# A change to a kernel

A Trainium2 kernel in raw Bass. Each change is traced through the code before it is run; then its result is given, and at the end why.

## The inputs

From the reference program:

~~~python
D_MODEL = 1024
BATCH = 1
SEQ = 1024
DEPTH = 1
PLE_DIM = 256
GDN_HEADS = 4
GDN_HEAD_DIM = 128
GDN_WIDTH = GDN_HEADS * GDN_HEAD_DIM
GDN_CONV = 4
GDN_CHUNK = 64
SB_HEADS = 8
SB_HEAD_DIM = 64
SB_WIDTH = SB_HEADS * SB_HEAD_DIM
SB_BLOCK = 128
D_MIX = GDN_WIDTH + SB_WIDTH
IN_COLS = 4 * GDN_WIDTH + 2 * GDN_HEADS + 3 * SB_WIDTH
N_GROUPS = 8
EXPERTS_PER_GROUP = 8
N_EXPERTS = N_GROUPS * EXPERTS_PER_GROUP
TOP_K = 2
D_EXPERT = D_MODEL // 4
MOE_BLOCK = 128
EPS = 1e-6
kernel_name = 'hybrid_gdn_stickbreak_hmoe_block'
_drawn_inputs = setup_inputs
def setup_inputs(seed: int = 0) -> dict:
    key = jax.random.key(seed)
    ks = jax.random.split(key, 22)
    f32 = jnp.float32
    def normal(k, shape, scale):
        return jax.random.normal(k, shape, f32) * scale
    def gain(k, shape):
        return 1.0 + 0.02 * jax.random.normal(k, shape, f32)
    return {
        'x': normal(ks[0], (BATCH, SEQ, D_MODEL), 1.0),
        'p': normal(ks[1], (DEPTH, BATCH, SEQ, PLE_DIM), 1.0),
        'ln_mix': gain(ks[2], (DEPTH, D_MODEL)),
        'w_in': normal(ks[3], (DEPTH, D_MODEL, IN_COLS), D_MODEL ** -0.5),
        'conv_w': normal(ks[4], (DEPTH, GDN_CONV, 3 * GDN_WIDTH), GDN_CONV ** -0.5),
        'a_log': jnp.log(jax.random.uniform(ks[5], (DEPTH, GDN_HEADS), f32, 1.0, 16.0)),
        'dt_bias': normal(ks[6], (DEPTH, GDN_HEADS), 0.1),
        'gdn_norm_w': gain(ks[7], (DEPTH, GDN_HEAD_DIM)),
        'sb_norm_w': gain(ks[8], (DEPTH, SB_HEAD_DIM)),
        'w_out': normal(ks[9], (DEPTH, D_MIX, D_MODEL), D_MIX ** -0.5),
        'ln_moe': gain(ks[10], (DEPTH, D_MODEL)),
        'w_router_group': normal(ks[11], (DEPTH, D_MODEL, N_GROUPS), D_MODEL ** -0.5),
        'b_router_group': normal(ks[12], (DEPTH, N_GROUPS), 0.01),
        'w_router_expert': normal(ks[13], (DEPTH, D_MODEL, N_EXPERTS), D_MODEL ** -0.5),
        'b_router_expert': normal(ks[14], (DEPTH, N_EXPERTS), 0.01),
        'w_expert_gate': normal(ks[15], (DEPTH, N_EXPERTS, D_MODEL, D_EXPERT), D_MODEL ** -0.5),
        'w_expert_up': normal(ks[16], (DEPTH, N_EXPERTS, D_MODEL, D_EXPERT), D_MODEL ** -0.5),
        'w_expert_down': normal(ks[17], (DEPTH, N_EXPERTS, D_EXPERT, D_MODEL), D_EXPERT ** -0.5),
        'ln_ple': gain(ks[18], (DEPTH, D_MODEL)),
        'w_ple_gate': normal(ks[19], (DEPTH, D_MODEL, D_MODEL), D_MODEL ** -0.5),
        'w_ple_proj': normal(ks[20], (DEPTH, PLE_DIM, D_MODEL), PLE_DIM ** -0.5),
        'ln_final': gain(ks[21], (D_MODEL,)),
    }
def setup_inputs(seed=0):
    import zlib
    import numpy as np
    out = dict(_drawn_inputs(seed))
    spreads = {}
    factors = {'a_log': 5.089,
     'dt_bias': 8.0,
     'gdn_norm_w': 5.471,
     'sb_norm_w': 3.176,
     'ln_moe': 3.077,
     'b_router_group': 6.598,
     'b_router_expert': 6.183,
     'ln_ple': 8.0,
     'ln_final': 2.748}
    for name, (base, spread) in spreads.items():
        noise = np.random.default_rng([zlib.crc32(name.encode()), seed]).standard_normal(out[name].shape)
        drawn = base * np.exp(spread * noise) if base else spread * noise
        out[name] = jnp.asarray(drawn.astype(out[name].dtype))
    for name, factor in factors.items():
        out[name] = (out[name] * factor).astype(out[name].dtype)
    return out
~~~

## The kernel

This version passes the check below. Parts that the changes do not touch are left out, as marked.

~~~python
import numpy as np
import concourse.bass as bass
from concourse import mybir
from contextlib import ExitStack
F32 = mybir.dt.float32
BF16 = mybir.dt.bfloat16
I32 = mybir.dt.int32
U32 = mybir.dt.uint32
ALU = mybir.AluOpType
ACT = mybir.ActivationFunctionType
AX = mybir.AxisListType
ds = bass.ds
P = 128
# ... lines 14 to 44 left out
def stage_front(nc, A, S):
# ... lines 46 to 51 left out
    qk_flat = S["qk_st"][:].rearrange("p s a t -> p (s a t)")
# ... lines 53 to 59 left out
    with ExitStack() as ctx:
        sb = lambda n, s, d=F32: ctx.enter_context(nc.sbuf_tensor(n, s, d))
        pb = lambda n, s, d=F32: ctx.enter_context(nc.psum_tensor(n, s, d))
        sems = []
        def sem(n):
            sems.append(nc.alloc_semaphore(n))
            return sems[-1]
# ... lines 67 to 112 left out
        const_in, nh_done, ss_done, ms_done, rs_done, xn_done, tr_done, hT_done, taps_tr, taps_ok = (sem(n) for n in (
            "const_in", "nh_done", "ss_done", "ms_done", "rs_done", "xn_done", "tr_done", "hT_done", "taps_tr", "taps_ok"))
# ... lines 115 to 129 left out
        with nc.Block() as block:
            @block.sync
            def _(sp):
# ... lines 133 to 138 left out
                def store_blocks(c0, c1):
                    for b in range(NBLK):
                        d = slice(b * BS, (b + 1) * BS)
                        sp.dma_start(lb_d[c0 * GH:c1 * GH, b].rearrange("n j i -> j n i"),
                                     decay_kk[d, c0 * GH:c1 * GH, d]).then_inc(lb_st, 16)
# ... lines 144 to 204 left out
                for i in range(2):
                    sp.dma_start(S["gst"][:, i], qkv_d.rearrange("(n p) t -> p n t", p=P)[:, :, i * P:(i + 1) * P]).then_inc(S["chunk_in"][i], 16)
                    sp.dma_start(S["qk_st"][:, i], sqk_d.rearrange("(a g p) t -> p a g t", a=2, p=P)[:, :, i, :]).then_inc(S["head_in"][i], 16)
# ... lines 208 to 212 left out
            def _(pe):
                def transposes(t):
# ... lines 215 to 219 left out
                    last.then_inc(tr_done, 1)
# ... lines 221 to 237 left out
                def token_rows(m, t, bank, c0, n):
                    if m >= 2:
                        pe.wait_ge(tok_read, m - 1)
                    for k in range(KT):
                        last = pe.matmul(psk[:, bank, 0:n], hT[:, k, t * P:(t + 1) * P], w_tok[:, k, c0:c0 + n],
# ... lines 243 to 357 left out
            def _(dve):
# ... lines 359 to 364 left out
                for t in range(NT + 1):
                    if t < NT:
                        dve.wait_ge(rs_done, t + 1)
                        if t >= 2:
                            dve.wait_ge(tr_done, t - 1)
                        dve.tensor_scalar(xn[t % 2], x_sb[:, t, :], rsx[:, t:t + 1], None, ALU.mult).then_inc(xn_done, 1)
                    if t >= 1:
                        dve.wait_ge(tr_done, t)
# ... lines 373 to 437 left out
                    hs = slice(c * GH, (c + 1) * GH)
                    row = lambda n: row_b[:, s, n, :].rearrange("p (h i) -> p h i", h=GH)
                    b3 = lambda v: v[:, hs].unsqueeze(2).to_broadcast([P, GH, P])
                    dve.wait_ge(row_in[s], 16 * (c // 2 + 1))
                    if c >= 2:
                        dve.wait_ge(mat_done, c - 1)
                    dve.tensor_tensor(dec[:, s], row(0), b3(cols[:, 0, :]), ALU.subtract).then_inc(diff_step, 1)
                    dve.wait_ge(diff_step, c + 1)
                    dve.tensor_scalar(dec[:, s], dec[:, s], 0.0, None, ALU.min).then_inc(diff_done, 1)
                    dve.wait_ge(exp_done, c + 1)
                    dve.tensor_tensor(dec[:, s], dec[:, s], b3(r_k), ALU.mult).then_inc(dk_done, 1)
                    dve.wait_ge(dk_done, c + 1)
                    dve.tensor_tensor(decay_qk[:, hs], dec[:, s], row(1), ALU.mult)
                    dve.tensor_tensor(decay_kk[:, hs], dec[:, s], row(2), ALU.mult).then_inc(mat_done, 1)
                    if c >= 2:
                        triangle(c - 2)
                triangle(NT - 2)
                triangle(NT - 1)
                dve.memset(u_sb[:, 0, 0:BS * BS], 0.0).then_inc(inv_step, 1)
                dve.wait_ge(inv_step, 1)
                dve.memset(u_sb[:, 0, 0:BS * BS:BS + 1], 1.0).then_inc(inv_step, 1)
                dve.wait_ge(lb_in, 16)
                for j in range(BS - 1):
                    m, n = BS - 1 - j, j + 1
                    o = outer[:, 0:m * n].rearrange("p (i c) -> p i c", i=m)
                    dve.wait_ge(inv_step, 2 + 2 * j)
                    dve.tensor_tensor(o, l_blk[:, j, j + 1:].unsqueeze(2).to_broadcast([P, m, n]),
                                      x_blk[:, j, 0:n].unsqueeze(1).to_broadcast([P, m, n]), ALU.mult).then_inc(inv_step, 1)
                    dve.wait_ge(inv_step, 3 + 2 * j)
                    dve.tensor_tensor(x_blk[:, j + 1:, 0:n], x_blk[:, j + 1:, 0:n], o, ALU.add).then_inc(
                        inv_step if j < BS - 2 else inv_done, 1)
            @block.gpsimd
            def _(pool):
                pool.memset(neghalf[:], -0.5).then_inc(nh_done, 1)
                pool.wait_ge(nh_done, 1)
                for t in range(NT):
                    pool.wait_ge(ss_done, t + 1)
                    pool.tensor_scalar(rsx[:, t:t + 1], ssx[:, t:t + 1], 1.0 / D, EPS, ALU.mult, ALU.add).then_inc(ms_done, 1)
                    pool.wait_ge(ms_done, t + 1)
                    pool.tensor_tensor(rsx[:, t:t + 1], rsx[:, t:t + 1], neghalf[:], ALU.pow).then_inc(rs_done, 1)
                for c in range(NT):
                    hs = slice(c * GH, (c + 1) * GH)
                    pool.wait_ge(mat_done, c + 1)
                    pool.affine_select(out=decay_qk[:, hs], in_=decay_qk[:, hs], compare_op=ALU.is_ge, fill=0.0, base=0,
                                       pattern=[[0, GH], [1, P]], channel_multiplier=-1)
                    pool.affine_select(out=decay_kk[:, hs], in_=decay_kk[:, hs], compare_op=ALU.is_gt, fill=0.0, base=0,
                                       pattern=[[0, GH], [1, P]], channel_multiplier=-1).then_inc(sel_done, 1)
        nc.clear_and_free_semaphores(sems)
        nc.all_engine_barrier()
ROUNDS = ((0, 2, 6, 7), (1, 3, 4, 5))
STRIPS = [[(t, n, c0, min(c0 + 512, (t + 1) * P), e) for n, t in enumerate(ts) for c0 in ((512, 0) if t >= 4 else (0,)) for e in range(2)]
          for ts in ROUNDS]
NS = len(STRIPS[0])
def stage_mixers(nc, A, S):
    ident, masks, dmask = S["ident"], S["masks"], S["dmask"]
    decay_qk, decay_kk = S["decay_qk"], S["decay_kk"]
    beta, col_kd, col_last, coef, col_q = S["beta"], S["col_kd"], S["col_last"], S["coef"], S["col_q"]
    w_o, nw, w_r, b_r, ln_row, z_sb = S["wide"], S["nw"], S["w_r"], S["b_r"], S["ln_row"], S["z_sb"]
    z_in, wo_in, nw_in, wo_ok, small_in = S["z_in"], S["wo_in"], S["nw_in"], S["wo_ok"], S["small_in"]
    v_sb, mx, x_diag = S["v_sb"], S["mx"], S["x_diag"]
    gst, qk_st = S["gst"], S["qk_st"]
    chunk_in, head_in, mask_in, dmask_in = S["chunk_in"], S["head_in"], S["mask_in"], S["dmask_in"]
    z_v = S["z_d"].rearrange("(t p) n -> p t n", p=P)
    qkv_v = S["qkv_d"].rearrange("(n p) t -> p n t", p=P)
    sqk_v = S["sqk_d"].rearrange("(a g p) t -> p a g t", a=2, p=P)
    assert len(STRIPS[1]) == NS and SH == NT and 2 * SD == P
    G = NT * NS
    at = lambda g: STRIPS[g // NS % 2][g % NS]
    with ExitStack() as ctx:
        sb = lambda n, s, d=F32: ctx.enter_context(nc.sbuf_tensor(n, s, d))
        pb = lambda n, s, d=F32: ctx.enter_context(nc.psum_tensor(n, s, d))
        sem = lambda n: ctx.enter_context(nc.semaphore(n))
        X, XT, Y = (sb(n, [P, GH, P]) for n in ("X", "XT", "Y"))
        QKT, vb, kd, R, VN = (sb(n, [P, GH, P]) for n in ("QKT", "vb", "kd", "Rr", "VN"))
        St, Sg = sb("St", [P, GH, P]), sb("Sg", [P, GH, P])
        nsq = sb("nsq", [P, GW])
        nss = sb("nss", [P, GH])
        nhalf = sb("nhalf", [P, GH])
        rem = sb("rem", [P, 2, 512])
        brk = sb("brk", [P, 2, 512])
# ... lines 518 to 524 stand in the diff
        OB = pb("OB", [P, 4, P])
        setup, past_ok = sem("m_setup"), sem("past_ok")
        qk_done, vt_done, kt_done, xt_done, XT_ok = (sem(n) for n in ("qk_done", "vt_done", "kt_done", "xt_done", "XT_ok"))
        y_done, z_done, ks_done, vn_done, o_done, ds_done = (sem(n) for n in ("y_done", "z_done", "ks_done", "vn_done", "o_done", "ds_done"))
        QKT_ok, vb_ok, kd_ok, X_ok, R_ok, Sg_ok, S_ok = (sem(n) for n in (
# ... lines 530 to 537 stand in the diff
            return [p for n, p in enumerate(pieces) if n * 2 * NS // len(pieces) == pos]
        def reach(e, s, n):
            if n > 0:
                e.wait_ge(s, n)
        with nc.Block() as block:
            @block.sync
            def _(sp):
                def load_z(t):
                    sp.dma_start(z_sb[:, t % 2], z_v[:, t, :]).then_inc(z_in[t % 2], 16)
                load_z(0)
                load_z(1)
                sp.dma_start(nw[:, 0:1], A["gdn_norm_w"][0].rearrange("(p a) -> p a", a=1)).then_inc(nw_in, 16)
                for r in range(P // SD):
                    sp.dma_start(nw[r * SD:(r + 1) * SD, 1:2], A["sb_norm_w"][0].rearrange("(p a) -> p a", a=1)).then_inc(nw_in, 16)
                sp.dma_start(w_o[:], A["w_out"][0].rearrange("(k p) c -> p k c", p=P)).then_inc(wo_in, 16)
                sp.dma_start(w_r[:, :, 0:NG], A["w_router_group"][0].rearrange("(p k) c -> p k c", k=KT)).then_inc(small_in, 16)
                sp.dma_start(w_r[:, :, NG:NG + NE], A["w_router_expert"][0].rearrange("(p k) c -> p k c", k=KT)).then_inc(small_in, 16)
                sp.dma_start(b_r[:, 0:NG], A["b_router_group"][0:1, :].to_broadcast([P, NG])).then_inc(small_in, 16)
                sp.dma_start(b_r[:, NG:NG + NE], A["b_router_expert"][0:1, :].to_broadcast([P, NE])).then_inc(small_in, 16)
                sp.dma_start(ln_row[:], A["ln_moe"][0:1, :].to_broadcast([P, D])).then_inc(small_in, 16)
                for i in range(NT - 2):
                    sp.wait_ge(S_ok, i + 1)
                    sp.dma_start(gst[:, i % 2], qkv_v[:, :, (i + 2) * P:(i + 3) * P]).then_inc(chunk_in[i % 2], 16)
                    if i % 2 and i // 2 + 2 < NT // 2:
                        sp.wait_ge(log_done, (i + 1) * NS)
                        sp.dma_start(qk_st[:, i // 2 % 2], sqk_v[:, :, i // 2 + 2, :]).then_inc(head_in[i // 2 % 2], 16)
                    sp.wait_ge(nm_ok, i + 1)
                    load_z(i + 2)
            @block.tensor
            def _(pe):
                def logits(g):
                    t, n, c0, c1, e = at(g)
                    i = g // NS
                    g2 = i // 2
                    if g % (2 * NS) == 0:
                        pe.wait_ge(head_in[g2 % 2], 16 * (g2 // 2 + 1))
                    if e == 0:
# ... lines 575 to 581 stand in the diff
                    reach(pe, ev_done, g - 1)
                    for b in range((c1 - c0) // P):
                        last = pe.transpose(TB[e][:, b * P:(b + 1) * P], wt[:, g % 3, b * P:(b + 1) * P], ident[:])
                    last.then_inc(tr_done, 1)
                def weighted(g):
                    t, n, c0, c1, e = at(g)
                    if g % NS == 0:
                        reach(pe, at_done, g // NS)
                    pe.wait_ge(ev_done, g + 1)
                    m = (c1 - c0) // P
                    h = g // (2 * NS) * 2 + e
                    for b in range(m):
                        last = pe.matmul(OB[:, n, e * SD:(e + 1) * SD], wT[:, e, b * P:(b + 1) * P], v_sb[:, c0 // P + b, h * SD:(h + 1) * SD],
                                         start=g % NS == 0 and b == 0, stop=g % NS == NS - 1 and b == m - 1)
                    last.then_inc(pv_done, 1)
                def delta(piece, i):
                    s = i % 2
                    q, k, v = gst[:, s, 0:GH], gst[:, s, GH:2 * GH], gst[:, s, 2 * GH:3 * GH]
                    if piece == "xq":
                        pe.wait_ge(chunk_in[s], 16 * (i // 2 + 1))
                        reach(pe, O_ok, i)
                        for h in range(GH):
                            last = pe.transpose(GC[:, h, :], X[:, h, :], ident[:])
                        last.then_inc(xt_done, 1)
                        for h in range(GH):
                            last = pe.matmul(GB[:, h, :], k[:, h, :], q[:, h, :], start=True, stop=True)
                        last.then_inc(qk_done, 1)
                    elif piece == "vt_kt":
                        for h in range(GH):
                            last = pe.transpose(GC[:, h, :], v[:, h, :], ident[:])
                        last.then_inc(vt_done, 1)
                        for h in range(GH):
                            last = pe.transpose(GA[:, h, :], k[:, h, :], ident[:])
                        last.then_inc(kt_done, 1)
                    elif piece[0] == "y":
                        n = int(piece[1])
                        if n == 1:
                            reach(pe, S_ok, i)
                            pe.wait_ge(init_ok, i + 1)
                        else:
                            pe.wait_ge(vb_ok, i + 1)
                            pe.wait_ge(kd_ok, i + 1)
                            pe.wait_ge(X_ok, i * LV + 1)
                        for h in range(GH):
                            last = pe.matmul(GA[:, h, :], decay_kk[:, i * GH + h, :], X[:, h, :], start=True, stop=True)
                        last.then_inc(y_done, 1)
                        if n > 1:
                            for h in range(GH):
                                last = pe.transpose(GC[:, h, :], X[:, h, :], ident[:])
                            last.then_inc(xt_done, 1)
                    elif piece[0] == "z":
                        n = int(piece[1])
                        pe.wait_ge(Y_ok, i * LV + n)
                        pe.wait_ge(XT_ok, i * LV + n)
                        if n == 1:
                            pe.wait_ge(QKT_ok, i + 1)
                        for h in range(GH):
                            if n == 1:
                                last = pe.matmul(GB[:, h, :], XT[:, h, :], Y[:, h, :], start=True, stop=True)
                            else:
                                last = pe.matmul(GC[:, h, :], Y[:, h, :], XT[:, h, :], start=True, stop=True)
                        last.then_inc(z_done, 1)
                    elif piece == "ks":
                        for h in range(GH):
                            last = pe.matmul(GA[:, h, :], k[:, h, :], St[:, h, :], start=True, stop=True)
                        last.then_inc(ks_done, 1)
                        for h in range(GH):
                            pe.matmul(GB[:, h, :], q[:, h, :], St[:, h, :], start=True, stop=True)
                    elif piece == "vn":
                        pe.wait_ge(R_ok, i + 1)
                        pe.wait_ge(X_ok, (i + 1) * LV)
                        for h in range(GH):
                            last = pe.matmul(GC[:, h, :], XT[:, h, :], R[:, h, :], start=True, stop=True)
                        last.then_inc(vn_done, 1)
                    elif piece == "ods":
                        pe.wait_ge(VN_ok, i + 1)
                        for h in range(GH):
                            last = pe.matmul(GA[:, h, :], kd[:, h, :], VN[:, h, :], start=True, stop=True)
                        last.then_inc(ds_done, 1)
                        for h in range(GH):
# ... lines 662 to 671 stand in the diff
                    if 2 <= g < G + 2:
                        transposes(g - 2)
                    if g >= 3:
                        weighted(g - 3)
                    if g < G:
                        for p in pieces_at(2 * (g % NS) + 1):
                            delta(p, g // NS)
            @block.scalar
            def _(act):
                flat = lambda x: x[:].rearrange("p h n -> p (h n)")
                def breaks(g):
                    t, n, c0, c1, e = at(g)
                    m = c1 - c0
                    act.wait_ge(log_done, g + 1)
                    reach(act, w_done, g - 1)
                    act.activation(rem[:, e, 0:m], LB[e][:, 0:m], ACT.Sigmoid, scale=-SD ** -0.5)
                    act.activation(brk[:, e, 0:m], LB[e][:, 0:m], ACT.Sigmoid, scale=SD ** -0.5).then_inc(sig_done, 1)
                def evacuate(g):
                    t, n, c0, c1, e = at(g)
                    m = c1 - c0
                    act.wait_ge(tr_done, g + 1)
                    reach(act, pv_done, g - 1)
                    act.activation(wT[:, e, 0:m], TB[e][:, 0:m], ACT.Copy).then_inc(ev_done, 1)
                def attended(i):
                    ts = ROUNDS[i % 2]
                    c = slice(GW + i // 2 * P, GW + (i // 2 + 1) * P)
                    act.wait_ge(pv_done, (i + 1) * NS)
                    if i % 2 == 0:
                        act.activation(mx[:, 0:3:2, c], OB[:, 0:2], ACT.Copy)
                        act.activation(mx[:, 6:8, c], OB[:, 2:4], ACT.Copy).then_inc(at_done, 1)
                    else:
                        act.activation(mx[:, 1, c], OB[:, 0], ACT.Copy)
                        act.activation(mx[:, 3:6, c], OB[:, 1:4], ACT.Copy).then_inc(at_done, 1)
                def delta(piece, i):
                    if piece[0] == "y":
                        n = int(piece[1])
                        act.wait_ge(y_done, i * LV + n)
                        act.activation(flat(Y), flat(GA), ACT.Copy).then_inc(Y_ok, 1)
                    if piece in ("xq", "y2"):
                        act.wait_ge(xt_done, i * LV + (1 if piece == "xq" else 2))
                        act.activation(flat(XT), flat(GC), ACT.Copy).then_inc(XT_ok, 1)
                    if piece == "xq" and i > 0:
                        act.wait_ge(O_ok, i)
                        reach(act, nss_ok, i - 1)
                        act.activation(nsq[:], mx[:, i - 1, 0:GW], ACT.Square).then_inc(nsq_ok, 1)
                    elif piece == "vn":
                        act.wait_ge(vn_done, i + 1)
                        act.activation(flat(VN), flat(GC), ACT.Copy).then_inc(VN_ok, 1)
                for g in range(G + 2):
                    if g < G:
                        breaks(g)
                        for p in pieces_at(2 * (g % NS)):
                            delta(p, g // NS)
                    if g >= 2:
                        evacuate(g - 2)
                    if g >= NS and g % NS == 3:
                        attended(g // NS - 1)
                    if g < G:
                        for p in pieces_at(2 * (g % NS) + 1):
                            delta(p, g // NS)
                attended(NT - 1)
            @block.vector
            def _(dve):
                dve.memset(St[:], 0.0).then_inc(setup, 1)
# ... lines 736 to 742 stand in the diff
                    m = c1 - c0
                    o = SEQ - (t + 1) * P
                    first = c1 == (t + 1) * P
                    dve.wait_ge(sig_done, g + 1)
                    if first:
# ... lines 748 to 756 stand in the diff
                    last = dve.tensor_scalar(w_o[:, k, :], w_o[:, k, :], nw[:, k // GH:k // GH + 1], None, ALU.mult)
                    if k == KT - 1:
                        last.then_inc(wo_ok, 1)
                def delta(piece, i):
                    s = i % 2
                    hs = slice(i * GH, (i + 1) * GH)
                    b3 = lambda x: x.unsqueeze(2).to_broadcast([P, GH, P])
                    if i == 1 and pieces.index(piece) < KT:
                        scale_w_o(pieces.index(piece))
                    if piece == "xq":
                        dve.wait_ge(qk_done, i + 1)
                        dve.tensor_tensor(QKT[:], GB[:], decay_qk[:, hs, :], ALU.mult).then_inc(QKT_ok, 1)
                    elif piece == "vt_kt":
                        dve.wait_ge(vt_done, i + 1)
                        dve.tensor_tensor(vb[:], GC[:], b3(beta[:, i, :]), ALU.mult).then_inc(vb_ok, 1)
                        dve.wait_ge(kt_done, i + 1)
                        dve.tensor_tensor(kd[:], GA[:], b3(col_kd[:, hs]), ALU.mult).then_inc(kd_ok, 1)
                    elif piece[0] == "z":
                        n = int(piece[1])
                        dve.wait_ge(z_done, i * LV + n)
                        dve.wait_ge(XT_ok, i * LV + n)
                        to, of = (X, GB) if n == 1 else (XT, GC)
                        dve.copy_predicated(to[:], masks[:, n - 1, :].unsqueeze(1).to_broadcast([P, GH, P]), of[:]).then_inc(X_ok, 1)
                        if n == 1 and i > 0:
                            dve.wait_ge(nsq_ok, i)
                            dve.tensor_reduce(nss[:], nsq[:].rearrange("p (h n) -> p h n", h=GH), AX.X, ALU.add).then_inc(nss_ok, 1)
                    elif piece == "y2" and i > 0:
                        o = mx[:, i - 1, 0:GW]
                        dve.wait_ge(nrs_ok, i)
                        dve.tensor_tensor(o.rearrange("p (h n) -> p h n", h=GH), o.rearrange("p (h n) -> p h n", h=GH),
                                          nss[:].unsqueeze(2).to_broadcast([P, GH, GD]), ALU.mult).then_inc(nz_step, 1)
                        dve.wait_ge(nz_step, i)
                        dve.wait_ge(z_in[1 - s], 16 * ((i - 1) // 2 + 1))
                        dve.tensor_tensor(o, o, z_sb[:, 1 - s], ALU.mult).then_inc(nm_ok, 1)
                    elif piece == "ks":
                        reach(dve, S_ok, i)
                        dve.tensor_tensor(Sg[:], St[:], b3(col_last[:, hs]), ALU.mult).then_inc(Sg_ok, 1)
                        dve.wait_ge(ks_done, i + 1)
                        for h in range(GH):
                            last = dve.scalar_tensor_tensor(R[:, h, :], GA[:, h, :], coef[:, i * GH + h:i * GH + h + 1], vb[:, h, :], ALU.mult, ALU.add)
                        last.then_inc(R_ok, 1)
                    elif piece == "ods":
                        dve.wait_ge(ds_done, i + 1)
                        dve.wait_ge(Sg_ok, i + 1)
                        dve.tensor_tensor(St[:], Sg[:], GA[:], ALU.add).then_inc(S_ok, 1)
                        o = mx[:, i, 0:GW]
                        dve.tensor_tensor(o.rearrange("p (h n) -> p h n", h=GH), GB[:], b3(col_q[:, hs]), ALU.mult).then_inc(o_step, 1)
                        dve.wait_ge(o_done, i + 1)
                        dve.wait_ge(o_step, i + 1)
                        dve.tensor_tensor(o, o, GC[:].rearrange("p h n -> p (h n)"), ALU.add).then_inc(O_ok, 1)
                for g in range(G):
                    scan(g)
                    for p in pieces_at(2 * (g % NS)) + pieces_at(2 * (g % NS) + 1):
# ... lines 810 to 833 stand in the diff
                    reach(pool, y_done, i * LV)
                    pool.tensor_tensor(blk(X[:]), x_diag[:, i * GH:(i + 1) * GH, :].unsqueeze(2).to_broadcast([P, GH, NBLK, BS]),
                                       blk(dmask[:].unsqueeze(1).to_broadcast([P, GH, P])), ALU.mult).then_inc(init_ok, 1)
                pool.wait_ge(dmask_in, 16)
                begin(0)
                for g in range(G):
                    i, k = g // NS, g % NS
                    if k == NS - 2 and i < NT - 1:
                        begin(i + 1)
                    if k == 5 and i > 0:
                        pool.wait_ge(nss_ok, i)
                        pool.tensor_scalar(nss[:], nss[:], 1.0 / GD, EPS, ALU.mult, ALU.add).then_inc(nms_ok, 1)
                        pool.wait_ge(nms_ok, i)
                        pool.tensor_tensor(nss[:], nss[:], nhalf[:], ALU.pow).then_inc(nrs_ok, 1)
                    weights(g)
CAP = 64
FAR = float(1 << 20)
def tiles_skewed(e, step):
    step(0, 0, 0, True, False)
    with e.Fori(0, NT // 2 - 1) as j:
        step(2 * j + 1, 1, j, False, False)
        step(2 * j + 2, 0, j + 1, False, False)
    step(NT - 1, 1, NT // 2 - 1, False, True)
def stage_output_projection(nc, A, S):
    ident, mx, lg_sb = (S[n] for n in ("ident", "mx", "lg_sb"))
    w_o, w_r, b_r, ln_row, z_sb = S["wide"], S["w_r"], S["b_r"], S["ln_row"], S["z_sb"]
    z_in, wo_ok, small_in = S["z_in"], S["wo_ok"], S["small_in"]
    NR = NG + NE
    HK = KT // 2
    x_v = A["x"][0].rearrange("(t p) d -> p t d", p=P)
    h_v = S["h_d"].rearrange("(t p) d -> p t d", p=P)
    with ExitStack() as ctx:
        sb = lambda n, s, d=F32: ctx.enter_context(nc.sbuf_tensor(n, s, d))
        pb = lambda n, s, d=F32: ctx.enter_context(nc.psum_tensor(n, s, d))
        sem = lambda n: ctx.enter_context(nc.semaphore(n))
        x_sb = sb("o_x", [P, 2, D])
        nh = sb("o_nh", [P, SH])
        msq = sb("msq", [P, 2, SW])
        mss = sb("mss", [P, 2, SH])
        gss = sb("gss", [P, GH])
        mT = sb("mT", [P, 2, KT, P])
        hss = sb("hss", [P, 2])
        hsq = sb("hsq", [P, D])
        h_sb = sb("h_sb", [P, 2, D])
        hT = sb("hT4", [P, KT, P])
        p_m = pb("p_m", [P, KT, P])
        p_h = pb("p_h", [P, KT, P])
        p_x = pb("p_x", [P, 2, 512])
        p_r = pb("p_r", [P, NR])
        const_ok = sem("o_const")
        msq_ok, ms_sum, ms_step, ms_ok, m_ok = (sem(n) for n in ("msq_ok", "ms_sum", "ms_step", "ms_ok", "m_ok"))
        gsq_ok, gs_sum, gs_step, gs_ok, gz_step, g_ok = (sem(n) for n in ("gsq_ok", "gs_sum", "gs_step", "gs_ok", "gz_step", "g_ok"))
        gtr_done, str_done, gT_ok, sT_ok, mm_done, x_ok, hs_ok, hp_step, hr_ok, h_ok = (sem(n) for n in (
            "gtr_done", "str_done", "gT_ok", "sT_ok", "mm_done", "x1_ok", "hs_ok", "hp_step", "hr_ok", "h_ok"))
        htr_done, hT_ok, r_done, lg_ok = (sem(n) for n in ("htr_done", "hT4_ok", "r_done", "lg_ok"))
        x_in = [sem("o_x_in0"), sem("o_x_in1")]
        passed = sem("o_passed")
        h_out = [sem("h_out0"), sem("h_out1")]
        row = lambda t, c=slice(None): mx[:, ds(t, 1), c].rearrange("p a n -> p (a n)")
        heads = lambda t: mx[:, ds(t, 1), GW:].rearrange("p a (h n) -> p (a h) n", h=SH)
        with nc.Block() as block:
            @block.sync
            def _(sp):
                def load_rows(t, s):
                    sp.dma_start(x_sb[:, s], x_v[:, ds(t, 1), :].rearrange("p a d -> p (a d)")).then_inc(x_in[s], 16)
                load_rows(0, 0)
                load_rows(1, 1)
                load_gate_up(sp, A, S, 0, 0)
                load_gate_up(sp, A, S, 1, 1)
                sp.sem_inc(h_out[0], 16)
                sp.sem_inc(h_out[1], 16)
                def store_h(t, s):
                    sp.wait_ge(h_ok, t + 1)
                    sp.dma_start(h_v[:, ds(t, 1), :].rearrange("p a d -> p (a d)"), h_sb[:, s]).then_inc(h_out[s], 16)
                with sp.Fori(0, NT // 2 - 1) as j:
                    for s in range(2):
                        sp.wait_ge(x_ok, 2 * j + s + 1)
                        load_rows(2 * j + s + 2, s)
                        store_h(2 * j + s, s)
                for s in range(2):
# ... lines 914 to 917 left out
            def _(pool):
                pool.memset(nh[:], -0.5).then_inc(const_ok, 1)
                pool.wait_ge(const_ok, 1)
                def heads_rms(t, s):
                    pool.wait_ge(ms_sum, t + 1)
                    pool.sem_inc(passed, 1)
# ... lines 924 to 926 left out
                def row_rms(t, s):
                    pool.wait_ge(hs_ok, t + 1)
                    pool.sem_inc(passed, 1)
# ... lines 930 to 932 left out
                def step(t, s, half_t, first, last):
                    if not last:
                        heads_rms(t + 1, 1 - s)
                    if first:
# ... lines 937 to 944 left out
            def _(act):
# ... lines 946 to 955 left out
                def h_squares(t, s):
# ... lines 957 to 959 left out
                    act.sem_inc(passed, 1)
# ... lines 961 to 964 left out
                def step(t, s, half_t, first, last):
                    if not first:
# ... lines 967 to 1036 left out
            def _(pe):
                def turn_g(t, first):
                    if not first:
# ... lines 1040 to 1043 left out
                def turn_s(t, first):
                    pe.wait_ge(m_ok, t + 1)
                    if not first:
# ... lines 1047 to 1069 left out
                def step(t, s, half_t, first, last):
                    pe.wait_ge(gT_ok, t + 1)
                    if not first:
                        pe.wait_ge(x_ok, t)
                    project(s, 0)
                    if first:
# ... lines 1076 to 1085 left out
                    if not first:
# ... lines 1087 to 1094 left out
def stage_route(nc, A, S):
    lg, gates, onehot, rank, npass = (S[n] for n in ("lg_sb", "gates", "onehot", "rank", "npass"))
    with ExitStack() as ctx:
        sb = lambda n, s, d=F32: ctx.enter_context(nc.sbuf_tensor(n, s, d))
        pb = lambda n, s, d=F32: ctx.enter_context(nc.psum_tensor(n, s, d))
        sem = lambda n: ctx.enter_context(nc.semaphore(n))
# ... lines 1101 to 1109 left out
        before = sb("before", [P, P], BF16)
# ... lines 1111 to 1115 left out
        with nc.Block() as block:
            @block.gpsimd
            def _(pool):
                pool.iota(i8[:], pattern=[[1, NG]], base=-NG, channel_multiplier=0, allow_small_or_imprecise_dtypes=True).then_inc(g_ok, 1)
                pool.iota(i64[:], pattern=[[1, NE]], base=0, channel_multiplier=0, allow_small_or_imprecise_dtypes=True).then_inc(g_ok, 1)
# ... lines 1121 to 1123 left out
                pool.affine_select(out=before[:], in_=before[:], compare_op=ALU.is_gt, fill=0.0, base=0,
                                   pattern=[[1, P]], channel_multiplier=-1).then_inc(g_ok, 1)
# ... lines 1126 to 1201 left out
def stage_experts(nc, A, S):
# ... lines 1203 to 1207 left out
    with ExitStack() as ctx:
        sb = lambda n, s, d=F32: ctx.enter_context(nc.sbuf_tensor(n, s, d))
        pb = lambda n, s, d=F32: ctx.enter_context(nc.psum_tensor(n, s, d))
        sem = lambda n: ctx.enter_context(nc.semaphore(n))
# ... lines 1212 to 1241 left out
        def pairs(e, first, body, last):
            first()
# ... lines 1244 to 1252 left out
        with nc.Block() as block:
# ... lines 1254 to 1274 left out
            def _(pool):
                pool.iota(slot_id[:].rearrange("p (a n) -> p a n", a=2), pattern=[[0, 2], [1, CAP]], base=0, channel_multiplier=0,
                          allow_small_or_imprecise_dtypes=True).then_inc(pset, 1)
                for k in range(2):
                    pool.iota(choice[:, 0, :, k], pattern=[[2 * P, NT]], base=k + 1, channel_multiplier=2,
                              allow_small_or_imprecise_dtypes=True).then_inc(pset, 1)
                    pool.iota(choice[:, 1, :, k], pattern=[[P, NT]], base=1, channel_multiplier=1,
# ... lines 1282 to 1290 left out
                def gather(col, s, n):
                    pool.sem_inc(passed, 1)
                    pool.tensor_copy(token_at[:, s:s + 1], tab[:, 1, ds(col, 1)]).then_inc(token_ok, 1)
                    pool.wait_ge(token_ok, n + 1)
                    pool.sem_inc(passed, 1)
# ... lines 1296 to 1298 left out
                def scatter(col, s, n, nth):
                    pool.wait_ge(y_out[s], nth * 16 + 16)
                    pool.sem_inc(passed, 1)
# ... lines 1302 to 1304 left out
                    pool.sem_inc(passed, 1)
# ... lines 1306 to 1327 left out
            def _(pe):
                def tokens(s, n, nth):
                    pe.wait_ge(xg_in[s], nth * 16 + 16)
                    pe.wait_ge(xT_ok, n + 1)
                    pe.sem_inc(passed, 1)
# ... lines 1333 to 1361 left out
                def one_pass(b):
# ... lines 1363 to 1370 left out
                    def first():
# ... lines 1372 to 1384 left out
                    pairs(pe, first, body, last)
                pe.sem_inc(xt_done, 1)
                pe.sem_inc(gu_done, 1)
                pe.sem_inc(ht_done, 1)
                pe.sem_inc(y_done, 1)
# ... lines 1390 to 1392 left out
            def _(act):
# ... lines 1394 to 1403 left out
                act.sem_inc(hT_ok, 1)
# ... lines 1405 to 1409 left out
            def _(dve):
                dve.sem_inc(xT_ok, 1)
                dve.sem_inc(hs_ok, 1)
                dve.sem_inc(ys_ok, 1)
# ... lines 1414 to 1447 left out
                def one_pass(b):
# ... lines 1449 to 1451 left out
                    def first():
# ... lines 1453 to 1462 left out
                    pairs(dve, first, body, last)
                passes(dve, one_pass)
def stage_per_layer_embedding(nc, A, S):
# ... lines 1466 to 1470 left out
    with ExitStack() as ctx:
        sb = lambda n, s, d=F32: ctx.enter_context(nc.sbuf_tensor(n, s, d))
        pb = lambda n, s, d=F32: ctx.enter_context(nc.psum_tensor(n, s, d))
        sem = lambda n: ctx.enter_context(nc.semaphore(n))
# ... lines 1475 to 1499 left out
        with nc.Block() as block:
            @block.sync
            def _(sp):
# ... lines 1503 to 1509 left out
                sp.sem_inc(out_done[0], 16)
                sp.sem_inc(out_done[1], 16)
# ... lines 1512 to 1525 left out
            def _(pool):
                pool.memset(nh[:], -0.5).then_inc(nh_ok, 1)
                pool.wait_ge(nh_ok, 1)
                def rms(t, s, n, summed, mid, done):
                    c = ss[:, s, n:n + 1]
                    pool.wait_ge(summed, t + 1)
                    pool.sem_inc(passed, 1)
# ... lines 1533 to 1544 left out
            def _(act):
                def before(t, s, first):
                    act.wait_ge(x2_ok, t + 1)
                    if not first:
                        act.wait_ge(s2_ok, t)
                    act.sem_inc(passed, 1)
# ... lines 1551 to 1555 left out
                def after(t, s, first):
                    act.wait_ge(g_done, t + 1)
                    if not first:
# ... lines 1559 to 1562 left out
                    act.sem_inc(passed, 1)
                    act.activation(sq[:], xrow(t), ACT.Square, accum_out=ss[:, s, 1:2]).then_inc(s3_ok, 1)
                def step(t, s, half_t, first, last):
                    if not last:
                        before_next(t, s)
                    after(t, s, first)
# ... lines 1569 to 1610 left out
            def _(pe):
                def transposes(t, s, first, nth):
                    pe.wait_ge(p_in[s], nth * 16 + 16)
                    if not first:
# ... lines 1615 to 1619 left out
                    if not first:
# ... lines 1621 to 1636 left out
                def step(t, s, half_t, first, last):
                    pe.wait_ge(xT_ok, t + 1)
                    pe.wait_ge(pT_ok, t + 1)
                    if not first:
# ... lines 1641 to 1645 left out
                    if not first:
# ... lines 1647 to 1651 left out
def build_program(nc, A):
# ... lines 1653 to 1656 left out
    with ExitStack() as whole:
# ... lines 1658 to 1668 left out
        with ExitStack() as mixing:
# ... lines 1670 to 1679 left out
            keep(mixing, "qk_st", [P, 2, 2, SEQ])
# ... lines 1681 to 1714 left out
~~~

## The check

Each version is built for the chip and then run in the instruction-level simulator with its race detector on. The run must end, and the outputs must be finite and agree with the reference within bounds. A version can fail by a data race, a semaphore race, a deadlock, NaN or inf, wrong values, a read of memory that it has not written, or a refusal by the build. The simulator fills memory that was never written with NaN and refuses most reads of bytes that still belong to an earlier tile. The race detector takes semaphore waits and drains, with what follows from them, as order. Queue order serves between TensorE's matmuls and transposes, except in the row-tile case below; on another engine it does not order a compute instruction's write after an earlier compute instruction's read, whatever the distance. It also counts as data races, when nothing orders them, two engines on one PSUM bank and 32-partition quadrant, reads included; two matmuls from different row tiles of one tiling mode into one bank and quadrant; and two Pool instructions in which different Q7 cores both read or both write the same 16 partitions, the cores being counted from each operand's start partition. A wait on an engine's compute instruction covers its earlier compute instructions. Most reads of SBUF or PSUM bytes last written under another tensor's name are refused, padding included.

## Change 1, to the kernel above

~~~diff
--- before.py
+++ after.py
@@ -518,7 +518,8 @@
         Pm = sb("Pm", [P, 2, SEQ + 1])
         wt = sb("wt", [P, 3, 512])
         wT = sb("wT", [P, 2, 512])
-        past = sb("past", [P, 512])
+        negb = sb("negb", [P, P], BF16)
+        identb = sb("identb", [P, P], BF16)
         GA, GB, GC = (pb(n, [P, GH, P]) for n in ("GA", "GB", "GC"))
         LB = [pb(f"LB{i}", [P, 512]) for i in range(2)]
         TB = [pb(f"TB{i}", [P, 512]) for i in range(2)]
@@ -530,8 +531,8 @@
             "QKT_ok", "vb_ok", "kd_ok", "X_ok", "R_ok", "Sg_ok", "S_ok"))
         Y_ok, VN_ok, O_ok, init_ok, o_step = (sem(n) for n in ("Y_ok", "VN_ok", "O_ok", "init_ok", "o_step"))
         nsq_ok, nss_ok, nms_ok, nrs_ok, nz_step, nm_ok = (sem(n) for n in ("nsq_ok", "nss_ok", "nms_ok", "nrs_ok", "nz_step", "nm_ok"))
-        log_done, sig_done, scan_done, w_step, w_done, tr_done, ev_done, pv_done, at_done = (sem(n) for n in (
-            "log_done", "sig_done", "scan_done", "w_step", "w_done", "wtr_done", "ev_done", "pv_done", "at_done"))
+        log_done, sig_done, scan_done, w_done, tr_done, ev_done, pv_done, at_done = (sem(n) for n in (
+            "log_done", "sig_done", "scan_done", "w_done", "wtr_done", "ev_done", "pv_done", "at_done"))
         LV = 2
         pieces = ["y1", "xq", "z1", "vt_kt", "y2", "z2", "ks", "vn", "ods"]
         def pieces_at(pos):
@@ -575,7 +576,13 @@
                         reach(pe, sig_done, g)
                     d = slice(e * SD, (e + 1) * SD)
                     pe.matmul(LB[e][:, 0:c1 - c0], qk_st[d, g2 % 2, 0, t * P:(t + 1) * P], qk_st[d, g2 % 2, 1, c0:c1],
-                              start=True, stop=True).then_inc(log_done, 1)
+                              start=True, stop=c1 != (t + 1) * P)
+                def strict(g):
+                    t, n, c0, c1, e = at(g)
+                    if c1 == (t + 1) * P:
+                        pe.matmul(LB[e][:, c1 - c0 - P:c1 - c0], identb[:], negb[:], start=False, stop=True).then_inc(log_done, 1)
+                    else:
+                        pe.sem_inc(log_done, 1)
                 def transposes(g):
                     t, n, c0, c1, e = at(g)
                     pe.wait_ge(w_done, g + 1)
@@ -662,10 +669,13 @@
                             last = pe.matmul(GC[:, h, :], QKT[:, h, :], VN[:, h, :], start=True, stop=True)
                         last.then_inc(o_done, 1)
                 pe.wait_ge(setup, 3)
+                pe.wait_ge(past_ok, 4)
                 for g in range(G + 3):
                     if g < G and g % 2 == 0:
                         logits(g)
                         logits(g + 1)
+                        strict(g)
+                        strict(g + 1)
                     if g < G:
                         for p in pieces_at(2 * (g % NS)):
                             delta(p, g // NS)
@@ -736,7 +746,6 @@
                 for n in range(2):
                     dve.memset(Pm[:, n, SEQ:SEQ + 1], 1.0).then_inc(setup, 1)
                 dve.wait_ge(setup, 3)
-                dve.wait_ge(past_ok, 2)
                 dve.wait_ge(mask_in, 16)
                 def scan(g):
                     t, n, c0, c1, e = at(g)
@@ -748,9 +757,8 @@
                         reach(dve, w_done, g - 1)
                     else:
                         dve.wait_ge(scan_done, g - 1)
-                    held = past[:, 512 - m:] if first else rem[:, e, 0:m]
-                    dve.tensor_tensor_scan(Pm[:, e, o + c0:o + c1][:, ::-1], rem[:, e, 0:m][:, ::-1], held[:, ::-1],
-                                           Pm[:, e, o + c1:o + c1 + 1], ALU.mult, ALU.max if first else ALU.bypass).then_inc(scan_done, 1)
+                    dve.tensor_tensor_scan(Pm[:, e, o + c0:o + c1][:, ::-1], rem[:, e, 0:m][:, ::-1], rem[:, e, 0:m][:, ::-1],
+                                           Pm[:, e, o + c1:o + c1 + 1], ALU.mult, ALU.bypass).then_inc(scan_done, 1)
                 def scale_w_o(k):
                     dve.wait_ge(wo_in, 16)
                     dve.wait_ge(nw_in, 48)
@@ -810,24 +818,21 @@
                         delta(p, g // NS)
             @block.gpsimd
             def _(pool):
-                pool.memset(past[:], 0.0).then_inc(past_ok, 1)
                 pool.memset(nhalf[:], -0.5)
-                pool.wait_ge(past_ok, 1)
-                pool.affine_select(out=past[:, 512 - P:], in_=past[:, 512 - P:], compare_op=ALU.is_gt, fill=1.0, base=0,
+                pool.memset(negb[:], 0.0).then_inc(past_ok, 1)
+                pool.memset(identb[:], 0.0).then_inc(past_ok, 1)
+                pool.wait_ge(past_ok, 2)
+                pool.affine_select(out=negb[:], in_=negb[:], compare_op=ALU.is_gt, fill=-1e30, base=0,
+                                   pattern=[[-1, P]], channel_multiplier=1).then_inc(past_ok, 1)
+                pool.affine_select(out=identb[:], in_=identb[:], compare_op=ALU.not_equal, fill=1.0, base=0,
                                    pattern=[[-1, P]], channel_multiplier=1).then_inc(past_ok, 1)
                 def weights(g):
                     t, n, c0, c1, e = at(g)
                     m = c1 - c0
                     o = SEQ - (t + 1) * P
-                    first = c1 == (t + 1) * P
                     pool.wait_ge(scan_done, g + 1)
                     reach(pool, tr_done, g - 2)
-                    pool.tensor_tensor(wt[:, g % 3, 0:m], brk[:, e, 0:m], Pm[:, e, o + c0 + 1:o + c1 + 1], ALU.mult).then_inc(
-                        w_step if first else w_done, 1)
-                    if first:
-                        pool.wait_ge(w_step, sum(at(f)[3] == (at(f)[0] + 1) * P for f in range(g + 1)))
-                        pool.affine_select(out=wt[:, g % 3, m - P:m], in_=wt[:, g % 3, m - P:m], compare_op=ALU.is_gt, fill=0.0, base=0,
-                                           pattern=[[-1, P]], channel_multiplier=1).then_inc(w_done, 1)
+                    pool.tensor_tensor(wt[:, g % 3, 0:m], brk[:, e, 0:m], Pm[:, e, o + c0 + 1:o + c1 + 1], ALU.mult).then_inc(w_done, 1)
                 def begin(i):
                     blk = lambda x: x.rearrange("p h (b c) -> p h b c", b=NBLK)
                     reach(pool, xt_done, i * LV)
~~~

### Trace

1. The diff, hunk by hunk.
   - SBUF: `past` [P,512] F32 goes; `negb` and `identb` [P,P] BF16 come.
   - Semaphores: `w_step` goes.
   - PE `logits`: the matmul into `LB[e]` loses its `log_done` increment, and `stop` becomes conditional. A new `strict(g)` either adds a bf16 matmul carrying `log_done`, or issues `pe.sem_inc(log_done, 1)`.
   - PE prologue: `pe.wait_ge(past_ok, 4)`; the loop issues `logits(g)`, `logits(g + 1)`, `strict(g)`, `strict(g + 1)`.
   - DVE: the `past_ok` wait goes, and the scan always uses `rem` with `ALU.bypass`.
   - Pool: builds `negb` and `identb`; `weights` becomes one multiply carrying `w_done`.

2. Space. `past` took 2048 bytes per partition and the two new tiles take 256 each, so SBUF shrinks. PSUM does not change.

3. Are the new constants written before they are read? Pool increments `past_ok` after each of the two memsets, waits for 2, and then each `affine_select` adds one. PE waits for 4, so both selects have finished. The unsignalled `memset(nhalf)` comes before the memsets, and Pool's own wait on `past_ok` 2 covers it before `nhalf` is used. Both selects have Pool operands in SBUF, and bf16 `affine_select` already occurs on `before`. This part is sound.

4. Is the mask the right one? `negb` keeps 0 where partition minus column is above 0 and is -1e30 otherwise. `identb` is the identity, so `identb.T @ negb` is `negb`: key j survives only for j < i. For t = 2, c1 = 384 and m = 384, and the added columns are 256:384, the diagonal block. In a masked place the logit is about -1e30. `rem` is the sigmoid of about +1.25e29, which is 1, and `brk` is the sigmoid of the opposite, which is 0. The old scan forced 1 through `past` and `ALU.max`. The new one multiplies by 1 from the seed `Pm[:, e, SEQ]` = 1.0, since o + c1 = 1024 on a first strip. The weight is then 0 · 1 = 0, as the removed select gave. All values are finite, so the arithmetic agrees.

5. PSUM accumulation. The logits matmul has `start=True`, which clears the bits of its 2 KiB bank and sets those of its m columns. The matmul between it and `strict(g)` goes to the other `LB`, another bank. `strict` has `start=False` on columns already set, so it adds. bf16 operands with fp32 PSUM output are legal.

6. Row tiles. `qk_st[d]` has 64 rows, at partition 0 for e = 0 and at 64 for e = 1; `strict` uses all 128 rows. Does the pair into one bank count as a collision? The rule given concerns different row tiles of one tiling mode. These are a 64-row tile and the full array, which are different modes, so it does not settle as a fault.

7. Removed waits on DVE and Pool. `past` has no reader left. `weights(g)` still waits for `scan_done` g+1, and DVE reached that through `sig_done` g+1, so `brk` and `rem` are ready. `wt[:, g % 3]` is still guarded by `reach(pool, tr_done, g - 2)`. `w_done` counts one per g as before. Dropping `w_step` leaves no waiter behind.

8. Which g take the `sem_inc` branch? `STRIPS[0]` has tiles 0, 2, 6, 7:
   - g = 0, 1: t = 0, c1 = 128, first.
   - g = 2, 3: t = 2, c1 = 384, first.
   - g = 4, 5: t = 6, c0 = 512, c1 = 896, first.
   - g = 6, 7: t = 6, c0 = 0, c1 = 512, while (t+1)·P = 896, so not first.
   - g = 8, 9: first; g = 10, 11: not first.

   In the second round, tiles 4 and 5 give four such strips again.

9. Count of `log_done`: one per g on either branch, so `act.wait_ge(log_done, g + 1)` and SP's `log_done` wait at `(i + 1) * NS` are reached. No deadlock follows.

10. Could increments meet the wrong wait? Before an even g's logits, `reach(pe, sig_done, g)` means ACT has finished `breaks(g - 1)`, which needed `log_done` g. At g = 6 the six earlier increments have therefore landed, and the two `sem_inc`s come from one sequencer in order. No semaphore race appears there.

11. What does `log_done` prove at g = 6? PE issues the matmul to `LB[0]` (512 columns, fp32), the matmul to `LB[1]`, and then `pe.sem_inc(log_done, 1)` twice. Neither matmul carries an increment any more. The Trainium skill's PSUM page states that semaphore operations run on the sequencer, which waits only for earlier instructions to be dispatched, and that an increment trailing a matmul is not a completion signal; the increment belongs on the producing matmul or on a drain. No drain is printed here, and `sem_inc` has no engine work to finish.

12. Consequence. ACT at `breaks(6)` waits for `log_done` 7 and then reads `LB[0][:, 0:512]`. That value can arrive while the matmul is still writing the bank. ACT's other wait, `reach(act, w_done, 5)`, concerns older strips. So a PE write and an ACT read of one bank and its quadrants are left unordered. Does anything else order them? The next PE instruction with an attached increment comes later and feeds other semaphores, none of which `breaks(6)` waits on.

13. The first-strip branch, by contrast, is closed: its increment rides on the strict matmul, matmuls complete in program order, and so the logits are covered. The gap repeats at g = 10 and on every even non-first strip of later rounds. For SP's reload of `qk_st`, `log_done` at `(i + 1) * NS` with i odd comes from t = 5's last strip, again a `sem_inc`, so its read by PE is uncovered in the same way.

14. Weighing. Mask, scan, constants and counts hold. The forecast is a data race on `LB[0]` at g = 6, between the logits matmul and ACT's Sigmoid read, on the ground that a sequencer's increment does not stand for the matmul before it. The remaining doubt is whether the check's rule that a wait on an engine's instruction covers earlier ones extends to `sem_inc`; the code does not show that.

Verdict before the run: it fails with a data race (chance of passing: 34 in 100).

### Result

The version read memory that it had not written, or went out of bounds.

~~~text
RuntimeError: Attempt to read data for psum tensor LB0 (id: 9) accessed memory that's potentially conflicting with
  - ps1 (line 62, 
~~~

## Trying a fix

Steps 11 and 12 found it: at g = 6 the bare `pe.sem_inc(log_done, 1)` releases the Sigmoid read. `LB0` had only columns 0:384 written, so 384:512 likely still belong to `ps1`, as the cut message reports. The increment must ride on the unmasked logits matmul.

~~~diff
--- before.py
+++ after.py
@@ -576,12 +576,12 @@
                         reach(pe, sig_done, g)
                     d = slice(e * SD, (e + 1) * SD)
-                    pe.matmul(LB[e][:, 0:c1 - c0], qk_st[d, g2 % 2, 0, t * P:(t + 1) * P], qk_st[d, g2 % 2, 1, c0:c1],
-                              start=True, stop=c1 != (t + 1) * P)
+                    last = pe.matmul(LB[e][:, 0:c1 - c0], qk_st[d, g2 % 2, 0, t * P:(t + 1) * P], qk_st[d, g2 % 2, 1, c0:c1],
+                                     start=True, stop=c1 != (t + 1) * P)
+                    if c1 != (t + 1) * P:
+                        last.then_inc(log_done, 1)
                 def strict(g):
                     t, n, c0, c1, e = at(g)
                     if c1 == (t + 1) * P:
                         pe.matmul(LB[e][:, c1 - c0 - P:c1 - c0], identb[:], negb[:], start=False, stop=True).then_inc(log_done, 1)
-                    else:
-                        pe.sem_inc(log_done, 1)
                 def transposes(g):
                     t, n, c0, c1, e = at(g)
~~~

Each strip now increments `log_done` once, on its last matmul into `LB[e]`, so both ACT's read and SP's reload of `qk_st` follow completed matmuls. The two strips of a pair share `t` and `c0`, so both take the same branch and the counts keep their order. Space is unchanged. The doubt left is the check's view of a 64-row matmul followed by a full-array one in one bank, or wrong values hidden by the first fault. Chance of passing: 82 in 100.

The patched version passed the check.

The run confirms that increments carried by the logits matmuls cure the fault, with nothing ordered beyond need and the mask still added on TensorE. It also shows that a 64-row matmul followed by a full-array one in one bank is accepted by the check; the patched version was not run on a chip. Nothing of the change is given up, and no other printed completion in `stage_mixers` is signalled by a bare `sem_inc`.

## Why change 1 failed

The deciding rule is the one that step 11 takes from the Trainium skill's PSUM page: a bare `sem_inc` trailing a matmul, with no drain or wait that covers the matmul, is no completion signal. Before the change each logits matmul carried its own `log_done` increment, so the Sigmoid read could not precede the write. The diagonal strips stay safe through the increment on the strict matmul.

On a chip the Sigmoid could take stale logits or collide with the TensorE write in the bank, so harm is real, though not run.

The trace in hindsight. Steps 11 and 12 found the right lines and the right strip. Step 14 then named only "a data race on `LB[0]` at g = 6". It assumed that the unordered pair would be reported as a race, without asking what the early read would find.

The strip widths of step 8 answer that: 128, 384 and 384 columns for g = 0, 2 and 4, against 512 for g = 6. The check's stated refusal of bytes last written under another tensor's name is met at the read itself when ACT runs ahead.

The doubt at the end of step 14, whether the rule on waits reaches `sem_inc`, is answered for the chip by the page cited in step 11. For the check the two runs answer it: the read was refused with the `sem_inc`, and the patched version, with the increment on the matmul, passed.

Step 13's second gap is false. Before SP's reload of `qk_st` comes `sp.wait_ge(S_ok, i + 1)`, and DVE gives that increment after `ds_done` i+1, which rides on the matmuls of piece `ods`. That piece stands at position 8 · 24 // 9 = 21, at the end of PE's iteration g % NS = 10, after `logits` of strips 10 and 11, so PE's reads of `qk_st` are covered without `log_done`.

To carry over. When a change moves a PE completion increment off the matmul onto a trailing `sem_inc`, do not take the wait as proof that the matmul before it has written PSUM, unless a drain or a wait on a later completion from PE covers that matmul. Then compare the columns the reader takes with those already written under that tensor's name, which, when the reader runs ahead, tells a refused read from a race.
